# A change to a kernel

A Trainium2 kernel in Tile for eight cores. Each change is traced through the code before it is run; then its result is given, and at the end why.

## The inputs

From the reference program:

~~~python
D_MODEL = 1024
BATCH = 1
SEQ = 1024
DEPTH = 2
GRID_W = 64
ATTN_Q_HEADS = 8
ATTN_KV_HEADS = 2
ATTN_HEAD_DIM = 64
ATTN_WIDTH = ATTN_Q_HEADS * ATTN_HEAD_DIM
ATTN_KV_WIDTH = ATTN_KV_HEADS * ATTN_HEAD_DIM
Q_BLOCK = 128
RET_HEADS = 4
RET_HEAD_DIM = 128
RET_WIDTH = RET_HEADS * RET_HEAD_DIM
RET_CHUNK = 128
N_BRANCHES = 2
ROPE_THETA = 10000.0
EPS = 1e-6
IN_SPLITS = (ATTN_WIDTH, ATTN_KV_WIDTH, ATTN_KV_WIDTH, ATTN_WIDTH,
             RET_WIDTH, RET_WIDTH, RET_WIDTH, RET_WIDTH, N_BRANCHES * D_MODEL)
D_IN = sum(IN_SPLITS)
kernel_name = "hybrid_gqa_retention_gated_encoder"
_drawn_inputs = setup_float32
def setup_float32(seed: int = 0) -> dict:
    key = jax.random.key(0)
    ks = jax.random.split(key, 14)
    f32 = jnp.float32
    x = jax.random.normal(ks[0], (BATCH, SEQ, D_MODEL), f32)
    norm_g = 1.0 + 0.02 * jax.random.normal(ks[1], (DEPTH, D_MODEL), f32)
    w_in = jax.random.normal(ks[2], (DEPTH, D_MODEL, D_IN), f32) * D_MODEL ** -0.5
    attn_q_norm = 1.0 + 0.02 * jax.random.normal(ks[3], (DEPTH, ATTN_HEAD_DIM), f32)
    attn_k_norm = 1.0 + 0.02 * jax.random.normal(ks[4], (DEPTH, ATTN_HEAD_DIM), f32)
    base_logit = jnp.log(2.0 ** (5.0 + jnp.arange(RET_HEADS, dtype=f32)) - 1.0)
    ret_decay_fwd = base_logit[None] + 0.1 * jax.random.normal(ks[5], (DEPTH, RET_HEADS), f32)
    ret_decay_bwd = base_logit[None] + 0.1 * jax.random.normal(ks[6], (DEPTH, RET_HEADS), f32)
    ret_gn_w = 1.0 + 0.02 * jax.random.normal(ks[7], (DEPTH, RET_WIDTH), f32)
    w_branch_attn = jax.random.normal(ks[8], (DEPTH, ATTN_WIDTH, D_MODEL), f32) * ATTN_WIDTH ** -0.5
    w_branch_ret = jax.random.normal(ks[9], (DEPTH, RET_WIDTH, D_MODEL), f32) * RET_WIDTH ** -0.5
    w_out = jax.random.normal(ks[10], (DEPTH, D_MODEL, D_MODEL), f32) * D_MODEL ** -0.5
    final_norm_g = 1.0 + 0.02 * jax.random.normal(ks[11], (D_MODEL,), f32)
    return {"x": x, "norm_g": norm_g, "w_in": w_in, "attn_q_norm": attn_q_norm,
            "attn_k_norm": attn_k_norm, "ret_decay_fwd": ret_decay_fwd,
            "ret_decay_bwd": ret_decay_bwd, "ret_gn_w": ret_gn_w,
            "w_branch_attn": w_branch_attn, "w_branch_ret": w_branch_ret,
            "w_out": w_out, "final_norm_g": final_norm_g}
def setup_float32(seed=0):
    import zlib
    import numpy as np
    out = dict(_drawn_inputs(seed))
    spreads = {}
    factors = {'norm_g': 2.789,
     'attn_q_norm': 8.0,
     'attn_k_norm': 8.0,
     'ret_gn_w': 6.353,
     'final_norm_g': 2.831}
    for name, (base, spread) in spreads.items():
        noise = np.random.default_rng([zlib.crc32(name.encode()), seed]).standard_normal(out[name].shape)
        drawn = base * np.exp(spread * noise) if base else spread * noise
        out[name] = __import__('jax').numpy.asarray(drawn.astype(out[name].dtype))
    for name, factor in factors.items():
        out[name] = (out[name] * factor).astype(out[name].dtype)
    return out
def setup_inputs():
    return {k: jnp.asarray(v).astype(jnp.bfloat16) for k, v in setup_float32(0).items()}
~~~

## The kernel

This version passes the check below. Parts that the changes do not touch are left out, as marked.

~~~python
import numpy as np
from concourse import mybir, bass
from concourse.masks import make_identity
from concourse.libnrt import PhysicalAddress, get_dma_mask_from_physical, logical_to_physical_core_id
F32 = mybir.dt.float32
F16 = mybir.dt.float16
BF16 = mybir.dt.bfloat16
ALU = mybir.AluOpType
ACT = mybir.ActivationFunctionType
AX = mybir.AxisListType
P = 128
NR = 8
EPS = 1e-6
GROUP = [list(range(NR))]
QA, KA, VA, GA, QR, KR, VR, GR, GM = 0, 512, 640, 768, 1280, 1792, 2304, 2816, 3328
OFF_K, OFF_V, OFF_KR, OFF_VR, PAY = 0, 256, 388, 900, 1412
# ... lines 17 to 27 left out
        parts.append(np.stack([c, c], axis=2).reshape(1024, hd))
        parts.append(np.stack([-sn, sn], axis=2).reshape(1024, hd))
    return np.concatenate(parts, axis=1).astype(np.float16)
def kernel(tc, ins, outs):
    nc = tc.nc
    V, S, G, T = nc.vector, nc.scalar, nc.gpsimd, nc.tensor
    pid = nc.sync.partition_id()
    par = pid % 2
# ... lines 36 to 39 left out
    def after(d, ins_):
        tc.add_manual_dep(d.ins, ins_.ins.name,
                          mybir.DependencyInfo(mybir.DependencyClass.Sync, mybir.DependencyReason.DATA),
                          reason="load after exchange")
    def ld(out, in_, depth=2):
        d = nc.sync.dma_start(out=out, in_=in_)
        if len(dma_log) >= depth:
            tc.add_manual_dep(d.ins, dma_log[-depth].ins.name,
# ... lines 48 to 62 left out
    ):
        def t1k(shape, name):
            return tp.tile(shape, F16, name=name, tag="t1k", bufs=15)
        def t2k(shape, dt, name):
            return tp.tile(shape, dt, name=name, tag="t2k", bufs=3)
        rope = cp.tile([P, 2, 384], F16, name="rope")
        rk = cp.tile([P, 1], F32, name="rk")
        gn_rows = cp.tile([16, P], BF16, name="gn_rows")
        qkw = cp.tile([P, 2, 2, 64], BF16, name="qkw")
        dec = cp.tile([P, 2, 8], BF16, name="dec")
        gnw = cp.tile([P, 2, 512], BF16, name="gnw")
        fng = cp.tile([P, 1024], BF16, name="fng")
        xb = [sp.tile([P, 1024], BF16, name=f"xb{m}", tag=("tgL", "tgs")[m]) for m in range(2)]
        nc.sync.dma_start(out=xb[0][:], in_=ins["x"][0, bass.ds(par * P, P), :])
        nc.sync.dma_start(out=xb[1][:], in_=ins["x"][0, bass.ds((1 - par) * P, P), :])
        nc.scalar.dma_start(out=dec[:, 0, :], in_=ins["ret_decay_fwd"].rearrange("l h -> (l h)").partition_broadcast(P))
# ... lines 79 to 84 stand in the diff
            v = src.rearrange("(k p) c -> p k c", p=P)
            o = 0
            for c, n in cols:
                ld(t[:, :, o:o + n], v[:, :, bass.ds(c, n)], depth)
                o += n
            return t
        def load_layer(l):
# ... lines 92 to 110 stand in the diff
                v = src.rearrange("(k p) c -> p k c", p=P)
                for j, c in ((0, par * 512), (1, (1 - par) * 512)):
                    dd = ld(t[:, j], v[:, :, bass.ds(c, 512)])
# ... lines 114 to 116 left out
                d[nm] = t
            for j, c in ((0, par * 512), (1, (1 - par) * 512)):
                t = wp.tile([P, 4, 1024], BF16, name="wt", tag="w")
# ... lines 120 to 128 stand in the diff
        identb = cp.tile([16, 16], BF16, name="identb")
        mhalf = cp.tile([P, 8], F32, name="mhalf")
        kscale = cp.tile([P, 1], F32, name="kscale")
        wz = cp.tile([P, 512], F16, name="wz")
        V.memset(wz[:], 0.0)
        V.memset(mhalf[:], -0.5)
        V.memset(kscale[:], float(np.log(P ** -0.5)))
        iot = sp.tile([P, 8, P], F32, name="iot", tag="AT", bufs=2)
        G.iota(iot[:], pattern=[[-P, 8], [1, P]], base=0, channel_multiplier=-1, allow_small_or_imprecise_dtypes=True)
        make_identity(nc, ident32[:])
        pay = [cp.tile([P, PAY], F16, name=f"pay{l}") for l in range(2)]
        every = cp.tile([P, NR, PAY], F16, name="every")
        qT = cp.tile([65, 8, P], F16, name="qT")
# ... lines 142 to 148 stand in the diff
            G.memset(pay[l][:, OFF_K:OFF_K + 256], 0.0)
            G.memset(pay[l][64:65, OFF_K:OFF_K + 256], 1.0)
            G.memset(pay[l][:, OFF_V:OFF_V + 132], 2.0)
        def keep_warm(n):
            ps = po_.tile([P, 512], F32, name="pso")
            for _ in range(n):
                T.matmul(ps[:], lhsT=wz[:, 0:P], rhs=wz[:], start=True, stop=True)
        junk1 = cp.tile([P, 1], F32, name="junk1")
        lg = cp.tile([P, 16], F32, name="lg")
        l1 = cp.tile([P, 16], F32, name="l1")
        nlg = cp.tile([P, 16], F32, name="nlg")
        gT = cp.tile([P, 16], F32, name="gT")
        dpos = cp.tile([P, 8, P], F16, name="dpos")
        dneg = cp.tile([P, 8, P], F16, name="dneg")
        dm = cp.tile([P, 2, 4, 2, 2, P], F16, name="dm")
        atab = cp.tile([P, 2, 2, 2, 2, 64], F16, name="atab")
        x = cp.tile([P, 1024], F32, name="x")
        x16 = cp.tile([P, 1024], F16, name="x16")
        ssx = cp.tile([P, 2, 2], F32, name="ssx")
        def make_atab(l, t):
            sc = 0.125 if t == 0 else 1.0
            w_ = qkw[:, t, l, :]
            wv = w_.rearrange("p (a f j) -> p a f j", a=2, f=2)
            for m in range(2):
                V.scalar_tensor_tensor(atab[:, l, t, m, 0, :], rope[:, m, 0:64], sc, w_, ALU.mult, ALU.mult)
                sv = rope[:, m, 64:128].rearrange("p (a f j) -> p a f j", a=2, f=2)
                ov = atab[:, l, t, m, 1, :].rearrange("p (a f j) -> p a f j", a=2, f=2)
                for f in range(2):
                    V.scalar_tensor_tensor(ov[:, :, f, :], sv[:, :, f, :], sc, wv[:, :, 1 - f, :], ALU.mult, ALU.mult)
        def rstd_x(l):
            ms = tp.tile([P, 8], F32, name="ms", bufs=4)
            r = tp.tile([P, 8], F32, name="rs", bufs=4)
# ... lines 181 to 199 stand in the diff
            V.tensor_scalar(ms[:, 0:n], ss, inv, EPS, ALU.mult, ALU.add)
            with tc.high_priority():
                G.tensor_tensor(r[:, 0:n], ms[:, 0:n], mhalf[:, 0:n], ALU.pow)
            return r
        def rope_rot(dst, t, tabc, tabs, nh, hd):
            a = t1k([P, 512], "ra")
            b = t1k([P, 512], "rb")
            n = nh * hd
            q = hd // 4
            av = a[:, 0:n].rearrange("p (h d) -> p h d", h=nh)
            tv = t.rearrange("p (h d) -> p h d", h=nh)
            V.tensor_tensor(av, tv, tabc.unsqueeze(1).to_broadcast([P, nh, hd]), ALU.mult)
# ... lines 212 to 214 left out
            for f in range(2):
                V.tensor_tensor(
                    b5[:, :, :, f, :], t5[:, :, :, 1 - f, :],
                    s4[:, :, f, :].unsqueeze(1).to_broadcast([P, nh, 2, q]), ALU.mult)
            V.tensor_tensor(dst, a[:, 0:n], b[:, 0:n], ALU.add)
        def sumsq(src, ss_col, eng):
            junk = t2k([P, 1024], F16, "junk")
            n = src.shape[-1]
            if eng == "act":
# ... lines 224 to 240 stand in the diff
                r = lg_ % 8
                pd = logical_to_physical_core_id(lg_ - r + (r ^ 1), arm.node_id_4, trn_type="TRN2")
                yield r % 2, arm.pa, PhysicalAddress.from_phys(pd)
        def fused_pair(cc, sem, moves):
            for p_, me, peer in each_arm():
                ts = []
                for k, (dst, src0, src1) in enumerate(moves):
                    n = 8 // len(moves)
                    m0 = ((1 << n) - 1) << (k * n)
                    ts.append(bass.RemoteDMATransfer(
                        dma_engine_mask=m0, src=src0, dst=bass.Dst(dst(p_), rid=me.rid, pnc=me.pnc, write_sem=sem.sem)))
                    ts.append(bass.RemoteDMATransfer(
                        dma_engine_mask=m0 << 8, src=src1, dst=bass.Dst(dst(p_), rid=peer.rid, pnc=peer.pnc, write_sem=sem.sem)))
                cc.remote_dma_fused(ts)
        def to_peer(cc, sem, dst, src):
            for p_, me, peer in each_arm():
                cc.remote_dma(dst, src, remote_sem=sem, pid=peer.pnc, routing_id=peer.rid, dma_engine_mask=0xffff)
        dflat = dec[:].rearrange("p a b -> p (a b)")
        V.tensor_scalar(l1[:], dflat, -1.0, None, ALU.mult)
        V.tensor_tensor(l1[:], l1[:], dflat, ALU.min)
        S.activation(l1[:], l1[:], ACT.Exp)
        S.activation(l1[:], l1[:], ACT.Ln, bias=1.0)
# ... lines 263 to 310 stand in the diff
                ugs = sp.tile([P, 2, 512], F16, name="ugs", tag="mT")
                qro, qrr, kr_ = [None] * 2, [None] * 2, [None] * 2
                def sq_red(z, nh):
                    n = nh * 64
                    sq = t2k([P, 512], F32, "sq")
                    S.activation(sq[:, 0:n].rearrange("p (h d) -> p h d", h=nh), z, ACT.Square)
                    ss = tp.tile([P, 8], F32, name="ss", bufs=4)
                    return sq, ss
                def red_ms(sq, ss, nh):
                    V.tensor_reduce(ss[:, 0:nh], sq[:, 0:nh * 64].rearrange("p (h d) -> p h d", h=nh), AX.X, ALU.add)
# ... lines 321 to 327 stand in the diff
                    qrr[m] = t1k([P, 256], "krr")
                    rope_rot(qn[:], zq[:, 256:512], atab[:, l, 0, m, 0, :], atab[:, l, 0, m, 1, :], 4, 64)
                    rope_rot(qrr[m][:], zq[:, 0:256], rope[:, m, 128:256], rope[:, m, 256:384], 2, P)
                    return qn
                def q_scale(m, qn, rs):
                    qro[m] = t1k([P, 256], "qro")
                    V.tensor_tensor(
                        qro[m][:].rearrange("p (h d) -> p h d", h=4), qn[:].rearrange("p (h d) -> p h d", h=4),
                        rs[:, 0:4].unsqueeze(2).to_broadcast([P, 4, 64]), ALU.mult)
                def q_T(m):
                    pt = pb.tile([P, 6, P], F16, name="psb")
                    for h in range(4):
                        T.transpose(pt[0:64, 2 + h, :], qro[m][:, h * 64:(h + 1) * 64], ident[:])
                    for h in range(2):
                        T.transpose(pt[:, h, :], qrr[m][:, h * P:(h + 1) * P], ident[:])
                    V.tensor_copy(out=qsT[:, m], in_=pt[0:64, 2:6, :])
# ... lines 344 to 351 stand in the diff
                    rope_rot(kr_[m][:], zr[:], rope[:, m, 128:256], rope[:, m, 256:384], 2, P)
                def kr_T():
                    pt = pb.tile([P, 2, 2, P], F16, name="psb")
                    for m in range(2):
                        for h in range(2):
                            T.transpose(pt[:, m, h, :], kr_[m][:, h * P:(h + 1) * P], ident[:])
# ... lines 358 to 371 stand in the diff
                def k_rope():
                    kn = t1k([P, 2, 64], "kn")
# ... lines 374 to 403 stand in the diff
                        T.transpose(pt[0:64, m, :], kro[:, m], ident[:])
                    S.copy(py[0:64, OFF_K:OFF_K + 256].rearrange("p (m c) -> p m c", m=2), pt[0:64, 0:2, :])
# ... lines 406 to 431 stand in the diff
                    fused_pair(cc, cc.sems[1], [
                        (lambda p_: qT[0:64, p_ * 4:p_ * 4 + 4, :], qsT[:, 0], qsT[:, 1]),
                        (lambda p_: qrT[:, p_ * 2:p_ * 2 + 2, :], qsR[:, 0], qsR[:, 1])])
                zr1 = kr_copy(1, r1_)
                kr_rope(1, zr1)
# ... lines 437 to 443 stand in the diff
                cc.wait_inc(cc.sems[0], inca, acquire=[every[:, :, 0:OFF_KR]])
                cc.wait_inc(cc.sems[1], 16, acquire=[qT[:], qrT[:]])
# ... lines 446 to 450 left out
                goT = sp.tile([P, 8, P], F16, name="goT", tag="goT")
                goa = sp.tile([P, 512], F16, name="goa")
                tgL = sp.tile([P, 2, 512], F16, name="tgL", tag="tgL")
                tgs = sp.tile([P, 2, 512], F16, name="tgs", tag="tgs")
                def qk1(g, h):
                    ps = pa.tile([P, 2, 512], F32, name="psa")
# ... lines 457 to 460 left out
                def nm_T(g):
                    pt = pb.tile([P, 4, P], F16, name="psb")
                    for h in range(4):
                        T.transpose(pt[0:65, h, :], nmz[:, g * 4 + h, :], ident[:])
                    V.tensor_copy(out=qT[64:65, g * 4:g * 4 + 4, :], in_=pt[64:65])
                PT = [None, None]
                def qk2(g, bs):
                    if PT[g] is None:
                        PT[g] = sp.tile([P, 4, 2, 4, P], F16, name="PT", tag="PT", bufs=2)
                    for b in bs:
                        j, m = b // 2, b % 2
                        ps = pf.tile([P, 512], F32, name="psf")
                        o = OFF_K + m * P
                        T.matmul(ps[:], lhsT=ev[0:65, 2 * j + g, o:o + P],
# ... lines 475 to 481 stand in the diff
                                o = OFF_V + m * 66
                                T.matmul(poa[:, h, :], lhsT=PT[g][:, j, m, h, :], rhs=ev[:, 2 * j + g, o:o + 65],
                                         start=(j == 0 and m == 0), stop=(j == 3 and m == 1))
                    return poa
                def av_out(g, poa):
                    rec = tp.tile([P, 4, 1], F32, name="rec")
# ... lines 488 to 495 stand in the diff
                        T.transpose(pt[:, k, :], goa[:, g * 256 + k * P:g * 256 + (k + 1) * P], ident[:])
                    S.copy(goT[:, g * 2:g * 2 + 2, :], pt[:])
                ATs = [None, None]
                def ret_s(s, jj):
                    if ATs[s] is None:
                        ATs[s] = sp.tile([P, 4, 2, 2, P], F16, name="AT", tag="AT", bufs=2)
                    pr = pa.tile([P, 2, 2, 2, P], F32, name="psa")
                    for j2 in range(2):
                        j = jj * 2 + j2
                        for m in range(2):
                            for hh in range(2):
                                o = OFF_KR + (m * 2 + hh) * P
                                T.matmul(pr[:, j2, m, hh, :], lhsT=ev[:, 2 * j + s, o:o + P], rhs=qrT[:, s * 2 + hh, :],
                                         start=True, stop=True)
                    return pr
                def ret_m(s, jj, pr):
                    V.tensor_tensor(ATs[s][:, jj * 2:jj * 2 + 2], pr[:], dm[:, s, jj * 2:jj * 2 + 2], ALU.mult)
                def ret_av(s, por):
                    for hh in range(2):
                        for j in range(4):
                            for m in range(2):
                                o = OFF_VR + m * 256 + hh * P
# ... lines 518 to 542 stand in the diff
                zmm("gm1", 1, 0, 512, ps[:], range(0, 2))
                qk2(0, (0, 1))
                qk1(1, 1)
                zmm("gm1", 1, 0, 512, ps[:], range(2, 4))
                qk2(0, (2, 3))
                qk1(1, 2)
                zmm("gm1", 1, 0, 512, ps[:], range(4, 6))
                qk2(0, (4, 5))
                qk1(1, 3)
                zmm("gm1", 1, 0, 512, ps[:], range(6, 8))
                qk2(0, (6, 7))
# ... lines 554 to 560 stand in the diff
                qk2(1, (0, 1))
                poa0 = av(0)
                pr01 = ret_s(0, 1)
# ... lines 564 to 571 stand in the diff
                por = po_.tile([P, 4, P], F32, name="pso")
                ret_av(0, por)
# ... lines 574 to 576 left out
                ugw = sp.tile([P, 4, P], F16, name="ugw")
                if l == 0:
                    V.tensor_scalar(gnw[:], gnw[:], 0.5, None, ALU.mult)
                G.tensor_tensor(ugw[:].rearrange("p (s h) c -> p s (h c)", s=2), ug[:, :, 256:512],
                                gnw[:, l, :].rearrange("p (s c) -> p s c", s=2), ALU.mult)
# ... lines 582 to 613 stand in the diff
                branch("wba", 0)
                tg = (tgL, tgR)
# ... lines 616 to 658 stand in the diff
        V.tensor_tensor(xf[:, 512:1024], x[:, 512:1024], fng[:, 512:1024], ALU.mult)
        r = rstd_x(1)
        V.tensor_scalar(ysend[:, 0:512], xf[:, 0:512], r[:, 0:1], None, ALU.mult)
        S.activation(ysend[:, 512:1024], xf[:, 512:1024], ACT.Copy, scale=r[:, 0:1])
        yn = wp.tile([P, 3, 1024], BF16, name="yn", tag="w")
        yf = [wp.tile([P, 4, 512], BF16, name=f"yf{c}", tag="w") for c in range(2)]
        with tc.collective(replica_groups=GROUP, shared_outs=[yn[:], yf[0][:], yf[1][:]], sems=3) as cc:
            for arm in tc.SwitchCoreId([mybir.EngineType.Pool], n=256):
# ... lines 667 to 669 left out
                masks = [get_dma_mask_from_physical(p, phys[0]) for p in phys]
# ... lines 671 to 688 left out
~~~

## The check

Each version is built for the chip and then run in the instruction-level simulator with its race detector on. The run must end, and the outputs must be finite and agree with the reference within bounds. A version can fail by a data race, a semaphore race, a deadlock, NaN or inf, wrong values, a read of memory that it has not written, or a refusal by the build. The simulator fills memory that was never written with NaN and refuses most reads of bytes that still belong to an earlier tile. Tile gives a tile its slot at its first write; tiles of one tag take their slots in the order in which the code first writes them, while other ready work may be reordered; a deadlock over slots is found when the kernel is built. The race detector takes semaphore waits and drains, with what follows from them, as order. Queue order serves between TensorE's matmuls and transposes, except in the row-tile case below; on another engine it does not order a compute instruction's write after an earlier compute instruction's read, whatever the distance. It also counts as data races, when nothing orders them, two engines on one PSUM bank and 32-partition quadrant, reads included; two matmuls from different row tiles of one tiling mode into one bank and quadrant; and two Pool instructions in which different Q7 cores both read or both write the same 16 partitions, the cores being counted from each operand's start partition. A wait on an engine's compute instruction covers its earlier compute instructions. Most reads of SBUF or PSUM bytes last written under another tensor's name are refused, padding included.

## Change 1, to the kernel above

~~~diff
--- before.py
+++ after.py
@@ -79,6 +79,8 @@
         nc.scalar.dma_start(out=dec[:, 1, :], in_=ins["ret_decay_bwd"].rearrange("l h -> (l h)").partition_broadcast(P))
         nc.sync.dma_start(out=rk[:], in_=rank_d[bass.ds(pid, 1), :].to_broadcast([P, 1]))
         nc.scalar.dma_start(out=gn_rows[:], in_=ins["norm_g"].rearrange("l (k p) -> (l k) p", p=P))
+        nc.scalar.dma_start(out=qkw[:, 0], in_=ins["attn_q_norm"].rearrange("l d -> (l d)").partition_broadcast(P))
+        nc.scalar.dma_start(out=qkw[:, 1], in_=ins["attn_k_norm"].rearrange("l d -> (l d)").partition_broadcast(P))
         def wload(src, cols, tag="w", depth=2):
             width = sum(n for _, n in cols)
             t = wp.tile([P, 8, width], BF16, name="wt", tag=tag, bufs=2 if tag == "wkv" else 8)
@@ -92,19 +94,20 @@
             d = {}
             wi = w_in[l]
             d["kv"] = wload(wi, [(KA + par * 64, 64), (VA + par * 64, 64)], "wkv")
-            d["q"] = wload(wi, [(QR + par * 256, 256), (QA + par * 256, 256)])
             if l == 0:
-                nc.sync.dma_start(out=qkw[:, 0], in_=ins["attn_q_norm"].rearrange("l d -> (l d)").partition_broadcast(P))
-                nc.sync.dma_start(out=qkw[:, 1], in_=ins["attn_k_norm"].rearrange("l d -> (l d)").partition_broadcast(P))
                 nc.sync.dma_start(out=rope[:, 0], in_=rope_d[bass.ds(pid * P, P), :])
                 nc.sync.dma_start(out=rope[:, 1], in_=rope_d[bass.ds((pid // 2) * 256 + (1 - par) * P, P), :])
+            d["q"] = wload(wi, [(QR + par * 256, 256), (QA + par * 256, 256)], depth=3)
             d["kr"] = wload(wi, [(KR + par * 256, 256), (VR + par * 256, 256)])
             d["gg"] = wload(wi, [(GA + par * 256, 256), (GR + par * 256, 256)])
             for b in range(2):
                 c0 = GM + b * 1024 + par * 512
-                d[f"gm{b}"] = wload(wi, [(c0, 256), (c0 + 256, 256)], depth=2 - (l == 0))
+                d[f"gm{b}"] = wload(wi, [(c0, 256), (c0 + 256, 256)])
             return d
         def load_late(l, d, gate):
+            if l == 0:
+                nc.sync.dma_start(out=gnw[:], in_=ins["ret_gn_w"].rearrange("l d -> (l d)").partition_broadcast(P))
+                nc.sync.dma_start(out=fng[:], in_=ins["final_norm_g"][:].partition_broadcast(P))
             first = True
             for nm, src in (("wba", w_ba[l]), ("wbr", w_br[l])):
                 t = wp.tile([P, 2, 4, 512], BF16, name="wt", tag="w")
@@ -120,9 +123,6 @@
                 for k2 in range(2):
                     ld(t[:, k2 * 2:k2 * 2 + 2], w_o[l][bass.ds(c + k2 * 256, 256), :].rearrange("(k p) c -> p k c", p=P))
                 d[f"wo{j}"] = t
-            if l == 0:
-                nc.sync.dma_start(out=gnw[:], in_=ins["ret_gn_w"].rearrange("l d -> (l d)").partition_broadcast(P))
-                nc.sync.dma_start(out=fng[:], in_=ins["final_norm_g"][:].partition_broadcast(P))
         wl = load_layer(0)
         ident32 = cp.tile([P, P], F32, name="ident32")
         ident = cp.tile([P, P], F16, name="ident")
@@ -142,7 +142,8 @@
         qrT = cp.tile([P, 4, P], F16, name="qrT")
         ug = cp.tile([P, 2, 512], F16, name="ug")
         tgR = cp.tile([P, 2, 512], F16, name="tgR")
-        hTr = cp.tile([P, 8, P], F16, name="hTr")
+        hTr = cp.tile([P, 1026], F16, name="hTr")
+        rsc = cp.tile([P, 2, 2], F32, name="rsc")
         nmz = cp.tile([P, 8, 65], F16, name="nmz")
         G.memset(nmz[:], 0.0)
         for l in range(2):
@@ -181,19 +182,29 @@
             V.scalar_tensor_tensor(ms[:, 0:1], ssx[:, l, 1:2], 1.0 / 1024, ssx[:, l, 0:1], ALU.mult, ALU.add)
             G.tensor_tensor(r[:, 0:1], ms[:, 0:1], mhalf[:, 0:1], ALU.pow)
             return r
-        def mask_exp(l, h):
-            i = l * 4 + h
-            ef = tp.tile([P, 8, P], F16, name="ef", bufs=2)
-            eb = tp.tile([P, 8, P], F16, name="eb", bufs=2)
-            S.activation(ef[:], dpos[:], ACT.Exp, scale=lg[:, i:i + 1], bias=kscale[:, 0:1])
-            S.activation(eb[:], dneg[:], ACT.Exp, scale=nlg[:, 8 + i:9 + i], bias=kscale[:, 0:1])
-            return h, ef, eb
-        def mask_min(hm):
-            h, ef, eb = hm
-            s, hh = h // 2, h % 2
-            for m in range(2):
-                b = m ^ s
-                V.tensor_tensor(dm[:, s, :, m, hh, :], ef[:, b::2, :], eb[:, b::2, :], ALU.min)
+        class Masks:
+            def __init__(self, l):
+                self.l, self.ne, self.nm, self.t = l, 0, 0, []
+            def exp(self, n=1):
+                for _ in range(n):
+                    h, b = divmod(self.ne, 2)
+                    i = self.l * 4 + h
+                    e = tp.tile([P, 8, P], F16, name="eb" if b else "ef", bufs=2)
+                    if b:
+                        S.activation(e[:], dneg[:], ACT.Exp, scale=nlg[:, 8 + i:9 + i], bias=kscale[:, 0:1])
+                    else:
+                        S.activation(e[:], dpos[:], ACT.Exp, scale=lg[:, i:i + 1], bias=kscale[:, 0:1])
+                    self.t.append(e)
+                    self.ne += 1
+            def min(self):
+                h = self.nm
+                ef, eb = self.t[2 * h:2 * h + 2]
+                s, hh = h // 2, h % 2
+                for m in range(2):
+                    b = m ^ s
+                    V.tensor_tensor(dm[:, s, :, m, hh, :], ef[:, b::2, :], eb[:, b::2, :], ALU.min)
+                self.nm += 1
+        masks = [Masks(l) for l in range(2)]
         def rstd_ms(ss, n, inv):
             ms = tp.tile([P, 8], F32, name="ms", bufs=4)
             r = tp.tile([P, 8], F32, name="rs", bufs=4)
@@ -224,17 +235,17 @@
                 S.activation(junk[:, 0:n], src, ACT.Square, accum_out=ss_col)
             else:
                 V.tensor_tensor_reduce(junk[:, 0:n], src, src, 1.0, 0.0, ALU.mult, ALU.add, ss_col)
-        def norm_pe(src, r):
-            dg = tp.tile([P, P], F16, name="dg")
-            V.tensor_scalar(dg[:], ident[:], r[:, 0:1], None, ALU.mult)
-            pt = pa.tile([P, 8, P], F32, name="psa")
-            for k in range(8):
-                T.matmul(pt[:, k, :], lhsT=src[:, k * P:(k + 1) * P], rhs=dg[:], start=True, stop=True)
-            return pt
-        def norm_out(pt, l, dst):
-            for a, b in ((0, 2), (2, 5), (5, 8)):
-                V.tensor_tensor(dst[:, a:b], pt[:, a:b],
+        def x_T(pt, src, ks=range(8)):
+            for k in ks:
+                T.matmul(pt[:, k, :], lhsT=src[:, k * P:(k + 1) * P], rhs=ident[:], start=True, stop=True)
+        def x_out(pt, l, dst, cuts):
+            dv = dst[:, 0:1024].rearrange("p (k q) -> p k q", k=8)
+            for a, b in cuts:
+                V.tensor_tensor(dv[:, a:b], pt[:, a:b],
                                 gT[:, l * 8 + a:l * 8 + b].unsqueeze(2).to_broadcast([P, b - a, P]), ALU.mult)
+        def rs_half(m, r):
+            V.tensor_copy(out=rsc[:, m, 0:1], in_=r)
+            V.tensor_scalar(rsc[:, m, 1:2], r, 0.5, None, ALU.mult)
         def each_arm():
             for arm in tc.SwitchCoreId([mybir.EngineType.Pool], n=256):
                 lg_ = arm.logical
@@ -263,48 +274,58 @@
         S.activation(junk1[:], kscale[:], ACT.Exp)
         V.tensor_copy(out=ident[:], in_=ident32[:])
         V.tensor_copy(out=identb[:], in_=ident32[0:16, 0:16])
-        V.tensor_scalar(dpos[:], iot[:], rk[:, 0:1], 0.0, ALU.add, ALU.max)
         gps = pb.tile([P, 16], BF16, name="psb")
-        keep_warm(14)
+        keep_warm(9)
         T.transpose(gps[:], gn_rows[:], identb[:])
         for l in range(2):
             w = wl
             shared = [every[:], qT[:], qrT[:], ug[:], tgR[:], hTr[:]]
+            mk = masks[l]
             with tc.collective(replica_groups=GROUP, shared_outs=shared, sems=6) as cc:
-                hTo = sp.tile([P, 8, P], F16, name="hTo")
+                hTo = sp.tile([P, 1026], F16, name="hTo")
                 hTp = hTr
                 if l == 0:
-                    hTp = sp.tile([P, 8, P], F16, name="hTp", tag="goT")
+                    hTp = sp.tile([P, 1026], F16, name="hTp", tag="goT")
                     ss0 = tp.tile([P, 8], F32, name="ss", bufs=4)
                     ss1 = tp.tile([P, 8], F32, name="ss", bufs=4)
-                    sumsq(xb[0][:], ss0[:, 0:1], "dve")
+                    pts = [pa.tile([P, 8, P], F32, name="psa") for m in range(2)]
+                    for m in range(2):
+                        x_T(pts[m], xb[m])
+                    keep_warm(2)
+                    V.tensor_copy(out=gT[:], in_=gps[:])
+                    x_out(pts[0], 0, hTo, ((0, 2), (2, 5), (5, 8)))
+                    sumsq(xb[0][:], ss0[:, 0:1], "act")
+                    sumsq(xb[1][:], ss1[:, 0:1], "act")
+                    x_out(pts[1], 0, hTp, ((0, 2), (2, 5), (5, 8)))
                     r0 = rstd_ms(ss0[:, 0:1], 1, 1.0 / 1024)
-                    sumsq(xb[1][:], ss1[:, 0:1], "dve")
+                    r1 = rstd_ms(ss1[:, 0:1], 1, 1.0 / 1024)
                     V.tensor_scalar(lg[:], dflat, 0.0, None, ALU.min)
                     V.tensor_tensor(lg[:], lg[:], l1[:], ALU.subtract)
                     V.tensor_scalar(nlg[:], lg[:], -1.0, None, ALU.mult)
-                    V.tensor_copy(out=gT[:], in_=gps[:])
-                    r1 = rstd_ms(ss1[:, 0:1], 1, 1.0 / 1024)
-                    pt0 = norm_pe(xb[0], r0)
-                    norm_out(pt0, l, hTo)
-                    pt1 = norm_pe(xb[1], r1)
-                    norm_out(pt1, l, hTp)
+                    rs_half(0, r0[:, 0:1])
+                    rs_half(1, r1[:, 0:1])
                     make_atab(0, 1)
-                    make_atab(0, 0)
+                    V.tensor_scalar(dpos[:], iot[:], rk[:, 0:1], 0.0, ALU.add, ALU.max)
                     V.tensor_scalar(dneg[:], iot[:], rk[:, 0:1], 0.0, ALU.add, ALU.min)
                     G.tensor_copy(out=x[:], in_=xb[0][:])
                 else:
-                    keep_warm(10)
+                    x_T(pt, x16, range(4))
+                    keep_warm(2)
+                    x_T(pt, x16, range(4, 8))
+                    keep_warm(2)
+                    x_out(pt, l, hTo, ((0, 4), (4, 6), (6, 8)))
                     r = rstd_x(0)
-                    pt = norm_pe(x16, r)
-                    keep_warm(4)
-                    norm_out(pt, l, hTo)
+                    V.tensor_copy(out=hTo[:, 1024:1026].bitcast(F32), in_=r[:, 0:1])
+                    rs_half(0, r[:, 0:1])
+                    for c in range(2):
+                        cs = slice(c * 512, c * 512 + 512)
+                        V.scalar_tensor_tensor(x[:, cs], po[c][:], 0.5, x[:, cs], ALU.mult, ALU.add)
                     to_peer(cc, cc.sems[4], hTr[:], hTo[:])
                     cc.wait_inc(cc.sems[4], 16, acquire=[hTr[:]])
                 hTs = (hTo, hTp)
                 def zmm(nm, m, c0, n, ps, ks=range(8)):
                     for k in ks:
-                        T.matmul(ps, lhsT=hTs[m][:, k, :], rhs=w[nm][:, k, c0:c0 + n], start=(k == 0), stop=(k == 7))
+                        T.matmul(ps, lhsT=hTs[m][:, k * P:(k + 1) * P], rhs=w[nm][:, k, c0:c0 + n], start=(k == 0), stop=(k == 7))
                 py = pay[l]
                 qsT = sp.tile([64, 2, 4, P], F16, name="qsT")
                 qsR = sp.tile([P, 2, 2, P], F16, name="qsR")
@@ -321,7 +342,7 @@
                     return rstd_ms(ss[:, 0:nh], nh, 1.0 / 64)
                 def q_copy(m, ps):
                     zq = t1k([P, 512], "zk")
-                    S.copy(zq[:], ps[:, 0])
+                    S.activation(zq[:], ps[:, 0], ACT.Copy, scale=rsc[:, m, 0:1])
                     return zq
                 def q_rope(m, zq):
                     qn = t1k([P, 256], "qn")
@@ -344,8 +365,9 @@
                     S.copy(qsR[:, m], pt[:, 0:2, :])
                 def kr_copy(m, ps):
                     zr = t1k([P, 256], "zr")
-                    S.copy(zr[:], ps[:, 0, 0:256])
-                    S.copy(py[:, OFF_VR + m * 256:OFF_VR + (m + 1) * 256], ps[:, 0, 256:512])
+                    S.activation(zr[:], ps[:, 0, 0:256], ACT.Copy, scale=rsc[:, m, 0:1])
+                    S.activation(py[:, OFF_VR + m * 256:OFF_VR + (m + 1) * 256], ps[:, 0, 256:512], ACT.Copy,
+                                 scale=rsc[:, m, 0:1])
                     kr_[m] = t1k([P, 256], "krr")
                     return zr
                 def kr_rope(m, zr):
@@ -358,14 +380,15 @@
                     return S.copy(py[:, OFF_KR:OFF_KR + 512].rearrange("p (m g q) -> p m g q", m=2, g=2), pt[:])
                 def gg_out(m, ps):
                     th = t2k([P, 512], F32, "th")
-                    S.activation(th[:], ps[:], ACT.Tanh, scale=0.5)
+                    S.activation(th[:], ps[:], ACT.Tanh, scale=rsc[:, m, 1:2])
                     V.scalar_tensor_tensor(ugs[:, m], th[:], 1.0, ps[:], ALU.add, ALU.mult)
                 def qslot():
                     return pa.tile([P, 2, 512], F32, name="psa")
-                kps = pf.tile([P, 512], F32, name="psf")
+                kps = po_.tile([P, 512], F32, name="pso")
                 zk = t1k([P, 2, 128], "zk")
                 def k_sq():
-                    S.copy(zk[:], kps[:, 0:256].rearrange("p (m c) -> p m c", m=2))
+                    for m in range(2):
+                        S.activation(zk[:, m], kps[:, m * P:(m + 1) * P], ACT.Copy, scale=rsc[:, m, 0:1])
                     r_ = sq_red(zk[:, :, 0:64], 2)
                     G.tensor_copy(out=py[:, OFF_V:OFF_V + 132].rearrange("p (m c) -> p m c", m=2)[:, :, 0:64], in_=zk[:, :, 64:128])
                     return r_
@@ -374,30 +397,10 @@
                     for m in range(2):
                         rope_rot(kn[:, m], zk[:, m, 0:64], atab[:, l, 1, m, 0, :], atab[:, l, 1, m, 1, :], 1, 64)
                     return kn
-                zmm("kv", 0, 0, 128, kps[:, 0:128])
-                if l == 0:
-                    zmm("kv", 1, 0, 128, kps[:, 128:256])
-                    sk = k_sq()
-                    rsk = red_ms(*sk, 2)
-                    kn = k_rope()
-                q0 = qslot()
-                zmm("q", 0, 0, 512, q0[:, 0])
-                zq0 = q_copy(0, q0)
-                sq0 = sq_red(zq0[:, 256:512].rearrange("p (h d) -> p h d", h=4), 4)
-                if l == 1:
-                    zmm("kv", 1, 0, 128, kps[:, 128:256])
-                    sk = k_sq()
-                    rq0 = red_ms(*sq0, 4)
-                    rsk = red_ms(*sk, 2)
-                    kn = k_rope()
-                    qn0 = q_rope(0, zq0)
-                kro = t1k([P, 2, 64], "kro")
-                V.tensor_tensor(kro[:], kn[:], rsk[:, 0:2].unsqueeze(2).to_broadcast([P, 2, 64]), ALU.mult)
-                if l == 0:
-                    rq0 = red_ms(*sq0, 4)
-                    qn0 = q_rope(0, zq0)
-                q1 = qslot()
-                zmm("q", 1, 0, 512, q1[:, 0], range(0, 4) if l == 0 else range(8))
+                def k_out():
+                    kro = t1k([P, 2, 64], "kro")
+                    V.tensor_tensor(kro[:], kn[:], rsk[:, 0:2].unsqueeze(2).to_broadcast([P, 2, 64]), ALU.mult)
+                    return kro
                 def k_send():
                     pt = pb.tile([P, 4, P], F16, name="psb")
                     for m in range(2):
@@ -406,26 +409,57 @@
                     with tc.high_priority():
                         return cc.remote_dma_broadcast_einops(every[:, :, 0:OFF_KR], py[:, 0:OFF_KR], remote_sem=cc.sems[0],
                                                               repeat="R p f -> S p R f")
-                if l == 0:
+                def q_sq(zq):
+                    return sq_red(zq[:, 256:512].rearrange("p (h d) -> p h d", h=4), 4)
+                zmm("kv", 0, 0, 128, kps[:, 0:128])
+                if l == 0:
+                    zmm("kv", 1, 0, 128, kps[:, 128:256])
+                    sk = k_sq()
+                    rsk = red_ms(*sk, 2)
+                    kn = k_rope()
+                    kro = k_out()
+                    make_atab(0, 0)
+                    mk.exp(2)
+                q0 = qslot()
+                zmm("q", 0, 0, 512, q0[:, 0])
+                zq0 = q_copy(0, q0)
+                sq0 = q_sq(zq0)
+                if l == 1:
+                    V.tensor_copy(out=rsc[:, 1, 0:1], in_=hTr[:, 1024:1026].bitcast(F32))
+                    V.tensor_scalar(rsc[:, 1, 1:2], rsc[:, 1, 0:1], 0.5, None, ALU.mult)
+                    zmm("kv", 1, 0, 128, kps[:, 128:256])
+                    sk = k_sq()
+                    rsk = red_ms(*sk, 2)
+                    rq0 = red_ms(*sq0, 4)
+                    kn = k_rope()
+                    kro = k_out()
+                    qn0 = q_rope(0, zq0)
+                else:
+                    rq0 = red_ms(*sq0, 4)
+                    qn0 = q_rope(0, zq0)
                     inca = k_send()
-                    zmm("q", 1, 0, 512, q1[:, 0], range(4, 8))
+                q1 = qslot()
+                zmm("q", 1, 0, 512, q1[:, 0])
                 q_scale(0, qn0, rq0)
                 zq1 = q_copy(1, q1)
-                sq1 = sq_red(zq1[:, 256:512].rearrange("p (h d) -> p h d", h=4), 4)
-                mk = [mask_exp(l, 0)]
+                sq1 = q_sq(zq1)
+                if l == 0:
+                    mk.exp(1)
                 r0_ = qslot()
-                zmm("kr", 0, 0, 512, r0_[:, 0], range(0, 4))
+                zmm("kr", 0, 0, 512, r0_[:, 0], range(0, 6))
                 if l == 1:
                     inca = k_send()
                 rq1 = red_ms(*sq1, 4)
+                qn1 = q_rope(1, zq1)
                 q_T(0)
-                qn1 = q_rope(1, zq1)
-                zmm("kr", 0, 0, 512, r0_[:, 0], range(4, 8))
+                zmm("kr", 0, 0, 512, r0_[:, 0], range(6, 8))
                 zr0 = kr_copy(0, r0_)
                 q_scale(1, qn1, rq1)
                 r1_ = qslot()
                 zmm("kr", 1, 0, 512, r1_[:, 0], range(0, 5))
                 q_T(1)
+                if l == 0:
+                    mk.exp(1)
                 kr_rope(0, zr0)
                 zmm("kr", 1, 0, 512, r1_[:, 0], range(5, 8))
                 with tc.high_priority():
@@ -437,7 +471,8 @@
                 g0_ = pf.tile([P, 512], F32, name="psf")
                 zmm("gg", 0, 0, 512, g0_[:])
                 gate = kr_T()
-                mk.append(mask_exp(l, 1))
+                if l == 0:
+                    mk.min()
                 with tc.high_priority():
                     incb = cc.remote_dma_broadcast_einops(every[:, :, OFF_KR:PAY], py[:, OFF_KR:PAY], remote_sem=cc.sems[5],
                                                           repeat="R p f -> S p R f")
@@ -475,7 +510,7 @@
                                  rhs=qT[0:65, g * 4:g * 4 + 4, :], start=True, stop=True)
                         S.activation(PT[g][:, j, m].rearrange("p h q -> p (h q)"), ps[:], ACT.Exp)
                 def av(g):
-                    poa = po_.tile([P, 4, 65], F32, name="pso")
+                    poa = po_.tile([P, 4, 65], F32, name="pso") if g == 0 else pa.tile([P, 4, 65], F32, name="psa")
                     for h in range(4):
                         for j in range(4):
                             for m in range(2):
@@ -488,8 +523,8 @@
                     V.reciprocal(rec[:], poa[:, :, 64:65])
                     oa = t1k([P, 4, 64], "oa")
                     V.tensor_tensor(oa[:], poa[:, :, 0:64], rec[:].to_broadcast([P, 4, 64]), ALU.mult)
-                    V.tensor_tensor(goa[:, g * 256:(g + 1) * 256], oa[:].rearrange("p h d -> p (h d)"),
-                                    ug[:, g, 0:256], ALU.mult)
+                    V.scalar_tensor_tensor(goa[:, g * 256:(g + 1) * 256], oa[:].rearrange("p h d -> p (h d)"),
+                                           rsc[:, 0, 0:1], ug[:, g, 0:256], ALU.mult, ALU.mult)
                 def goa_T(g):
                     pt = pb.tile([P, 2, P], F16, name="psb")
                     for k in range(2):
@@ -518,25 +553,28 @@
                                 T.matmul(por[:, s * 2 + hh, :], lhsT=ATs[s][:, j, m, hh, :], rhs=ev[:, 2 * j + s, o:o + P],
                                          start=(j == 0 and m == 0), stop=(j == 3 and m == 1))
                 def gm_out(m, b, ps):
-                    S.activation((tgL, tgs)[m][:, b], ps[:], ACT.Tanh, scale=0.5)
+                    S.activation((tgL, tgs)[m][:, b], ps[:], ACT.Tanh, scale=rsc[:, m, 1:2])
                 qk1(0, 0)
                 qk1(0, 1)
                 gg_out(0, g0_)
+                if l == 1:
+                    mk.exp(1)
                 g1_ = pf.tile([P, 512], F32, name="psf")
                 zmm("gg", 1, 0, 512, g1_[:], range(0, 4))
                 qk1(0, 2)
                 zmm("gg", 1, 0, 512, g1_[:], range(4, 8))
-                mask_min(mk[0])
+                if l == 0:
+                    mk.exp(1)
                 gg_out(1, g1_)
                 fused_pair(cc, cc.sems[2], [(lambda p_: ug[:, p_, :], ugs[:, 0], ugs[:, 1])])
                 cc.wait_inc(cc.sems[2], 16, acquire=[ug[:]])
                 qk1(0, 3)
-                mk.append(mask_exp(l, 2))
-                mask_min(mk[1])
+                if l == 0:
+                    mk.min()
+                    mk.exp(2)
                 ps = po_.tile([P, 512], F32, name="pso")
                 zmm("gm0", 1, 0, 512, ps[:])
                 gm_out(1, 0, ps)
-                mk.append(mask_exp(l, 3))
                 nm_T(0)
                 qk1(1, 0)
                 ps = po_.tile([P, 512], F32, name="pso")
@@ -554,7 +592,9 @@
                 gm_out(1, 1, ps)
                 to_peer(cc, cc.sems[3], tgR[:], tgs[:])
                 cc.wait_inc(cc.sems[3], 16, acquire=[tgR[:]])
-                mask_min(mk[2])
+                if l == 0:
+                    mk.exp(1)
+                mk.min()
                 pr00 = ret_s(0, 0)
                 nm_T(1)
                 ret_m(0, 0, pr00)
@@ -564,8 +604,9 @@
                 av_out(0, poa0)
                 ret_m(0, 1, pr01)
                 qk2(1, (2, 3))
+                if l == 0:
+                    mk.min()
                 pr10 = ret_s(1, 0)
-                mask_min(mk[3])
                 ret_m(1, 0, pr10)
                 qk2(1, (4, 5))
                 goa_T(0)
@@ -582,32 +623,40 @@
                 gmp = pf.tile([P, 512], F32, name="psf")
                 zmm("gm0", 0, 0, 512, gmp[:], range(0, 3))
                 ret_av(1, por)
-                zmm("gm0", 0, 0, 512, gmp[:], range(3, 8))
+                nx = masks[1] if l == 0 else None
+                if l == 0:
+                    make_atab(1, 1)
+                    make_atab(1, 0)
                 orr = t2k([P, 4, P], F32, "orr")
                 S.copy(orr[:], por[:])
-                gm_out(0, 0, gmp)
+                poa1 = av(1)
+                zmm("gm0", 0, 0, 512, gmp[:], range(3, 8))
                 gor = sp.tile([P, 4, P], F16, name="gor")
                 bst = tp.tile([P, 4, 6], F32, name="bst")
                 mv = tp.tile([P, 4, 2], F32, name="mv")
                 for h in range(4):
                     V.bn_stats(bst[:, h, :], orr[:, h, :])
+                av_out(1, poa1)
+                if l == 0:
+                    nx.exp(1)
+                goa_T(1)
+                gm_out(0, 0, gmp)
                 for h in range(4):
                     V.bn_aggr(mv[:, h, :], bst[:, h, :])
                 rr = rstd_ms(mv[:, :, 1], 4, 1.0)
                 yr = t2k([P, 4, P], F32, "yr")
                 for h in range(4):
                     V.scalar_tensor_tensor(yr[:, h, :], orr[:, h, :], mv[:, h, 0:1], ugw[:, h, :], ALU.subtract, ALU.mult)
-                poa1 = av(1)
-                av_out(1, poa1)
-                goa_T(1)
-                V.tensor_tensor(gor[:], yr[:], rr[:, 0:4].unsqueeze(2).to_broadcast([P, 4, P]), ALU.mult)
-                pa_t = [pf.tile([P, 512], F32, name="psf") for c in range(2)]
-                pr_t = [pa.tile([P, 512], F32, name="psa") for c in range(2)]
+                rr2 = tp.tile([P, 4], F32, name="rr2")
+                V.tensor_scalar(rr2[:], rr[:, 0:4], rsc[:, 0, 0:1], None, ALU.mult)
+                V.tensor_tensor(gor[:], yr[:], rr2[:].unsqueeze(2).to_broadcast([P, 4, P]), ALU.mult)
+                pa_t, pr_t = [None] * 2, [None] * 2
                 def branch(nm, c):
                     i = 0 if nm == "wba" else 1
+                    t = (pf, pa)[i].tile([P, 512], F32, name=("psf", "psa")[i])
                     for k in range(4):
-                        T.matmul((pa_t, pr_t)[i][c][:], lhsT=goT[:, 4 * i + k, :], rhs=w[nm][:, c, k, :],
-                                 start=(k == 0), stop=(k == 3))
+                        T.matmul(t[:], lhsT=goT[:, 4 * i + k, :], rhs=w[nm][:, c, k, :], start=(k == 0), stop=(k == 3))
+                    (pa_t, pr_t)[i][c] = t
                 gmq = po_.tile([P, 512], F32, name="pso")
                 zmm("gm1", 0, 0, 512, gmq[:], range(0, 2))
                 branch("wba", 1)
@@ -616,43 +665,58 @@
                 m0 = [t1k([P, 512], "m0") for c in range(2)]
                 m1 = [t1k([P, 512], "m1") for c in range(2)]
                 mm = [t1k([P, 512], "mm") for c in range(2)]
+                if l == 0:
+                    nx.exp(2)
                 pt = pb.tile([P, 4, P], F16, name="psb")
                 for k in range(4):
                     T.transpose(pt[:, k, :], gor[:, k, :], ident[:])
                 S.copy(goT[:, 4:8, :], pt[:])
                 for c in (1, 0):
                     V.scalar_tensor_tensor(m0[c][:], tg[c][:, 0], 1.0, pa_t[c][:], ALU.add, ALU.mult)
-                zmm("gm1", 0, 0, 512, gmq[:], range(2, 6))
+                zmm("gm1", 0, 0, 512, gmq[:], range(2, 8))
+                gm_out(0, 1, gmq)
                 branch("wbr", 1)
                 branch("wbr", 0)
-                zmm("gm1", 0, 0, 512, gmq[:], range(6, 8))
-                gm_out(0, 1, gmq)
+                if l == 0:
+                    nx.exp(1)
+                    nx.min()
                 mT = sp.tile([P, 8, P], F16, name="mT", tag="mT")
                 po = [pf.tile([P, 512], F32, name="psf") for c in range(2)]
-                for c in (1, 0):
-                    V.scalar_tensor_tensor(m1[c][:], tg[c][:, 1], 1.0, pr_t[c][:], ALU.add, ALU.mult)
-                    V.tensor_tensor(mm[c][:], m0[c][:], m1[c][:], ALU.add)
-                    pt = pb.tile([P, 4, P], F16, name="psb")
+                ptm = pb.tile([P, 8, P], F16, name="psb")
+                def merge(c, a, b):
+                    cs = slice(a * P, b * P)
+                    V.scalar_tensor_tensor(m1[c][:, cs], tg[c][:, 1, cs], 1.0, pr_t[c][:, cs], ALU.add, ALU.mult)
+                    V.tensor_tensor(mm[c][:, cs], m0[c][:, cs], m1[c][:, cs], ALU.add)
+                def merge_T(c, a, b):
+                    for k in range(a, b):
+                        T.transpose(ptm[:, c * 4 + k, :], mm[c][:, k * P:(k + 1) * P], ident[:])
+                    S.copy(mT[:, c * 4 + a:c * 4 + b, :], ptm[:, c * 4 + a:c * 4 + b, :])
+                def w_out(c, o):
+                    cs = slice(o * 512, o * 512 + 512)
                     for k in range(4):
-                        T.transpose(pt[:, k, :], mm[c][:, k * P:(k + 1) * P], ident[:])
-                    S.copy(mT[:, c * 4:c * 4 + 4, :], pt[:])
-                    for o in range(2):
-                        cs = slice(o * 512, o * 512 + 512)
-                        for k in range(4):
-                            T.matmul(po[o][:], lhsT=mT[:, c * 4 + k, :], rhs=w[f"wo{c}"][:, k, cs],
-                                     start=(c == 1 and k == 0), stop=(c == 0 and k == 3))
-                if l == 0:
-                    make_atab(1, 1)
-                    make_atab(1, 0)
+                        T.matmul(po[o][:], lhsT=mT[:, c * 4 + k, :], rhs=w[f"wo{c}"][:, k, cs],
+                                 start=(c == 1 and k == 0), stop=(c == 0 and k == 3))
+                merge(1, 0, 2)
+                merge(1, 2, 4)
+                merge(0, 0, 4)
+                merge_T(1, 0, 2)
+                merge_T(1, 2, 4)
+                w_out(1, 0)
+                merge_T(0, 0, 4)
+                w_out(1, 1)
+                w_out(0, 0)
+                w_out(0, 1)
+                if l == 0:
+                    pt = pa.tile([P, 8, P], F32, name="psa")
+                    nx.min()
+                xo = x16 if l == 0 else x
                 for c in range(2):
                     cs = slice(c * 512, c * 512 + 512)
-                    V.scalar_tensor_tensor(x[:, cs], po[c][:], 0.5, x[:, cs], ALU.mult, ALU.add)
-                    sumsq(x[:, cs], ssx[:, l, c:c + 1], "act")
+                    V.scalar_tensor_tensor(xo[:, cs], po[c][:], 0.5, x[:, cs], ALU.mult, ALU.add)
+                    sumsq(xo[:, cs], ssx[:, l, c:c + 1], "act")
                 V.tensor_scalar(ssx[:, l, 0:1], ssx[:, l, 0:1], 1.0 / 1024, EPS, ALU.mult, ALU.add)
                 if l == 0:
-                    for c in range(2):
-                        cs = slice(c * 512, c * 512 + 512)
-                        V.tensor_copy(out=x16[:, cs], in_=x[:, cs])
+                    nx.exp(2)
         ysend = sp.tile([P, 1024], BF16, name="ysend", tag="tgL")
         xf = sp.tile([P, 1024], F32, name="xf", tag="AT", bufs=2)
         G.tensor_tensor(xf[:, 0:512], x[:, 0:512], fng[:, 0:512], ALU.mult)
~~~

### Trace

1. Hunks in order.
 - `qkw` loads move to the scalar queue. `rope` loads go ahead of `q`, which gets depth 3, and `gm` uses depth 2. `gnw`/`fng` load at the head of `load_late`.
 - `hTr` becomes [P, 1026] and `rsc` [P, 2, 2] F32 is new.
 - `mask_exp`/`mask_min` become class `Masks`, with counters `ne` and `nm` and one object per layer.
 - `norm_pe`/`norm_out` become `x_T`/`x_out`/`rs_half`, so the row scale is applied after the projections.
 - The layer start is rewritten. Layer 1 reads the old `po` and `pt`, and sends rstd inside `hTo`.
 - `q_copy`, `kr_copy`, `gg_out`, `k_sq` and `gm_out` take `rsc` scales. `kps` moves from `psf` to `pso`.
 - The k/q sequence is reordered and masks are spread over layer 0.
 - `av(1)` moves to `psa`. `av_out` and `rr2` multiply by `rsc`.
 - The tail uses one `ptm` bank, `merge`, `merge_T`, `w_out`, and writes `x16`.

2. Loads. `qkw` keeps its name and is first read in `make_atab`, after its DMA in code order. `rope` is likewise loaded before its readers. In `ld`, depth 3 only indexes `dma_log[-3]`, an earlier DMA, so no cycle arises. `gnw` and `fng` still precede their readers.

3. Does the peer get a valid rstd? `V.tensor_copy(out=hTo[:, 1024:1026].bitcast(F32), in_=r[:, 0:1])` writes bytes 2048 to 2051, which are 4-byte aligned. `x_out` writes columns 0 to 1023. `to_peer` sends all 1026 columns, and `cc.wait_inc(cc.sems[4], 16, acquire=[hTr[:]])` precedes `rsc[:, 1, 0:1]` reading them. In layer 0 those two columns are neither written nor read. This closes.

4. Is the deferred scale algebraically complete? k, v, q, kr and vr get `rsc[:, m, 0:1]` at PSUM evacuation. The tanh arguments get the half scale. `ugs` stays unscaled: `(th + 1) * ps`. `fused_pair` sends `ugs[:, 0]` to the core itself and `ugs[:, 1]` to its peer, so a received `ug` holds only own tokens. `av_out` multiplies by `rsc[:, 0, 0:1]` and `rr2` does the same for retention. The factor appears once on each path. The fp16 range holds for activations of tens. This closes.

5. Operand rules. `ACT.Copy` with a [P, 1] scale already appears for `ysend`. `x_T` mixes a BF16 or F16 stationary operand with F16 `ident`, as `norm_pe` did with `dg`. Every V operand starts at partition 0 except those left unchanged. Each new `scalar_tensor_tensor` has at most one PSUM tensor. Nothing is refused on what is printed.

6. PSUM slots. `po[0]` and `po[1]` stay live into layer 1. Their readers `V.scalar_tensor_tensor(x[:, cs], po[c][:], 0.5, ...)` stand before the next `psf` tile, `g0_`, because `kps` is now `pso`. `kps` follows `keep_warm` in `pso`, and no `pso` tile is opened until `gm0`. The layer-1 `pt` is 4 KiB; k 0 to 3 fills one bank and k 4 to 7 the next. `pr_t` readers (`merge`) precede its first write. `poa1` is read by `av_out(1, poa1)` before `pr_t` is written. No cycle appears.

7. One bank in `ptm`: can a transpose collide with `S.copy(mT...)`? 8 x 128 x 2 = 2048 bytes, one bank shared by TensorE and ScalarE. The Trainium skill's PSUM page makes a same-bank overlap an error. Both accesses name one tensor, and Tile serializes two engines on one bank within a tensor. The data are transposes, so no accumulation is lost. This closes.

8. `t1k`, 15 slots. The longest hold is `zq0` in layer 1. After it come zk, ra, rb, kn, ra, rb, kro, ra, rb, qn, ra, rb, which is 12 more before `q_rope(0, zq0)` last reads it. In layer 1 `kro` is followed by qn, krr, four rotation tiles, qro and zq1, 8 in all, before `k_send`. Both fit.

9. Mask trips in layer 0, `masks[0]`. Exponentials: `mk.exp(2)` makes h0 ef and eb. Then `exp(1)`, `exp(1)` make h1. Then `min` (h0), `exp(1)` (h2 ef), `min` (h1), `exp(2)` (h2 eb, h3 ef), `exp(1)` (h3 eb), `min` (h2), `min` (h3). Total 8 exponentials and 4 mins. Each two-slot reuse follows its `min`: h2 ef comes after the h0 min and h3 ef after the h1 min. Layer 0 is complete.

10. Mask trips for layer 1, `masks[1]`. During layer 0: `nx.exp(1)` (h0 ef), `nx.exp(2)` (h0 eb, h1 ef), `nx.exp(1)` (h1 eb), `nx.min()` (h0), `nx.min()` (h1), `nx.exp(2)` (h2 ef, h2 eb). So `ne` = 6 and `nm` = 2. During layer 1 the only unconditional or `l == 1` calls are `if l == 1: mk.exp(1)` and the bare `mk.min()`. That gives `ne` = 7 (h3 ef) and `nm` = 3 (h2).

11. Is there another layer-1 call? The first `mk.min()` after `kr_T`, the one before `mk.exp(2)`, and the one before `pr10 = ret_s(1, 0)` all stand under `if l == 0`. So do `mk.exp(1)` after `zmm("gg", 1, ...)` and the one before the bare `mk.min()`. Left-out lines are untouched by the change and cannot call the new class. Hence h3 eb of layer 1 is never computed, and `dm[:, 1, :, m, 1, :]` is never rewritten.

12. What does `ret_m(1, jj, ...)` read in layer 1? It reads `dm[:, s, jj * 2:jj * 2 + 2]` with s = 1, including hh = 1. Those bytes hold layer 0's head 3 mask, written under the same tensor name. They are finite, initialized and ordered, so no read refusal, race or NaN arises. `self.t[4:6]` exists for the h2 min, so Python raises nothing either.

13. Size of the error. Head 3 has base logit ln 255, so log decay is near -1/256 per position. `ret_decay_fwd` and `ret_decay_bwd` add 0.1 times a normal draw per layer, so the two layers' rates differ by about 14 percent typically. At distance 256 the mask is off by roughly that much. Group normalization removes a common scale but not the changed profile, and the `ret_gn_w` factor 6.353 enlarges the retention branch. One retention head of four in the last layer is wrong by several percent, and the output by perhaps a few percent. The bounds are not printed, so a loose bound could let it through.

14. Weighing. `po` surviving into layer 1 and rstd travelling in `hTr` close by steps 6 and 3. The missing exponential and minimum for layer 1, head 3 are certain on every schedule and raise no error by themselves. The forecast is finite outputs that differ from the reference, with the remaining doubt on the bound's width.

Verdict before the run: it gives wrong values (chance of passing: 14 in 100).

### Result

The version produced NaN or inf.

~~~text
concourse.bass_interp.WorkerFailure: Worker process crashed during simulation: 2 (exit code 1), 3 (exit code 1), 4 (exit code 1), 5 (exit code 1), 7 (exit code 1), 8 (exit code 1)
Worker 2 raised bass_rust.NonfiniteError: hTo_1766 has 5 nan elements, 0.003807261208576998%
(The other workers' errors are in this exception's `raised`, and on stderr.)
~~~

## Trying a fix

The message names `hTo_1766`: 5 NaN elements at 0.0038073 percent give 131328 elements, which is 128 x 1026, so the widened tile is checked as F16. Layer 0 never reads columns 1024 and 1025. In layer 1 `to_peer` sends all of `hTo`, after `hTo[:, 1024:1026].bitcast(F32)` received rstd. The low 16 bits of an fp32 value are arbitrary mantissa bits; read as F16, about one in 32 has an all-ones exponent, some 4 of 128 rows. Step 3 checked alignment, but not this. The pair must hold finite F16 numbers: rstd rounded to F16 suffices, written to both columns and read from one, because the projections' other operands are already 16-bit. Steps 10 and 11 name a second fault: layer 1 stops at `ne` = 7, `nm` = 3. The last exponential and minimum must run in both layers.

~~~diff
--- before.py
+++ after.py
@@ -316,5 +316,5 @@
                     x_out(pt, l, hTo, ((0, 4), (4, 6), (6, 8)))
                     r = rstd_x(0)
-                    V.tensor_copy(out=hTo[:, 1024:1026].bitcast(F32), in_=r[:, 0:1])
+                    V.tensor_copy(out=hTo[:, 1024:1026], in_=r[:, 0:1].to_broadcast([P, 2]))
                     rs_half(0, r[:, 0:1])
                     for c in range(2):
@@ -426,5 +426,5 @@
                 sq0 = q_sq(zq0)
                 if l == 1:
-                    V.tensor_copy(out=rsc[:, 1, 0:1], in_=hTr[:, 1024:1026].bitcast(F32))
+                    V.tensor_copy(out=rsc[:, 1, 0:1], in_=hTr[:, 1024:1025])
                     V.tensor_scalar(rsc[:, 1, 1:2], rsc[:, 1, 0:1], 0.5, None, ALU.mult)
                     zmm("kv", 1, 0, 128, kps[:, 128:256])
@@ -593,6 +593,5 @@
                 to_peer(cc, cc.sems[3], tgR[:], tgs[:])
                 cc.wait_inc(cc.sems[3], 16, acquire=[tgR[:]])
-                if l == 0:
-                    mk.exp(1)
+                mk.exp(1)
                 mk.min()
                 pr00 = ret_s(0, 0)
@@ -605,6 +604,5 @@
                 ret_m(0, 1, pr01)
                 qk2(1, (2, 3))
-                if l == 0:
-                    mk.min()
+                mk.min()
                 pr10 = ret_s(1, 0)
                 ret_m(1, 0, pr10)
~~~

Both sent columns now hold rstd as finite F16, with a relative rounding near 2^-11. Layer 1 reaches `ne` = 8 and `nm` = 4. Its last `eb` takes the slot of head 1, whose minimum was issued in layer 0, and the fourth minimum precedes `ret_m(1, 0, pr10)`, so no slot cycle arises. The remaining risk is a fault in layer 1 that the stopped run never reached; the printed orders show none. Chance of passing: 83 in 100.

The patched version passed the check.

The pass confirms that the peer rstd can travel as finite F16 and that the whole patch meets the bounds; it was not run on a chip. The first two hunks remove the words that the check objected to and give up fp32 precision of the peer's rstd, while the core's own stays fp32; the last two remove the stale mask, which a chip would have used as well. No run tested the two mask hunks alone. Removing the guard from an earlier layer-0 `mk.exp(1)` and `mk.min()` would also bring the counts to 8 and 4.

## Why change 1 failed

The deciding rule is that a finiteness check judges elements under the dtype through which they are accessed, not under the dtype whose bits were stored; the message's element count shows that this access was F16. Before the change `hTo` held only F16 products written as F16, so its words were real numbers. For the second fault, a mask that is kept across layers must be rewritten for every head in each layer, and counters in code hide a missing call.

On a chip the send moves bytes and the reader casts them back to F32, so only the checker objects to this.

The trace in hindsight. Step 3 quoted the guilty line but tested alignment, the columns written and sent, the wait and layer 0's use of the columns. It never asked what the two halves of an fp32 are when taken as F16. The bitcast, the declaration of `hTo` and an estimate over 128 rows showed the risk before any run. Step 14 repeated that closure, and its forecast of finite outputs rested on it.

Steps 10 and 11 found a real second fault. The patched version does not have it: its last two hunks make `mk.exp(1)` and `mk.min()` unconditional. The failing version stopped on `hTo`, by the printed accesses at layer 1's send, before `ret_m(1, jj, ...)` could use the stale mask, so the size of that error is not known from a run. Ranking it first was wrong because the NaN words are met earlier.

To carry over. When a change carries fp32 bits through an fp16 tile by a bitcast, check whether any access before the cast back takes the tile as fp16, and work out which bit patterns are NaN or inf there.
